# A change to a kernel

A Trainium2 kernel in Tile. Each change is traced through the code before it is run; then its result is given, and at the end why.

## The inputs

From the reference program:

~~~python
D_MODEL = 2048
BATCH = 1
SEQ = 256
DEPTH = 2
CHUNK = 64
EPS = 1e-6
N_EVEN = (DEPTH + 1) // 2
N_ODD = DEPTH // 2
GM_BLOCK = 128
GM_GROUPS = 8
GM_WIDTH = D_MODEL
GM_GROUP_DIM = GM_WIDTH // GM_GROUPS
SSM_D_INNER = D_MODEL
SSM_HEAD_DIM = 64
SSM_HEADS = SSM_D_INNER // SSM_HEAD_DIM
SSM_GROUPS = 4
SSM_HEADS_PER_GROUP = SSM_HEADS // SSM_GROUPS
SSM_STATE = 128
SSM_CONV = 4
SSM_CHUNK = CHUNK
SSM_CONV_DIM = SSM_D_INNER + 2 * SSM_GROUPS * SSM_STATE
EVEN_IN = 2 * GM_WIDTH + SSM_D_INNER + SSM_CONV_DIM + SSM_HEADS
EVEN_MIX = GM_WIDTH + SSM_D_INNER
MLA_HEADS = 16
MLA_Q_RANK = 512
MLA_KV_RANK = 512
MLA_NOPE = 128
MLA_ROPE = 64
MLA_V = 128
MLA_QK = MLA_NOPE + MLA_ROPE
ODD_IN = MLA_Q_RANK + MLA_KV_RANK + MLA_ROPE
ATTN_BLOCK = 128
ROPE_THETA = 10000.0
MAX_OFFSET_CHUNKS = 64
D_FF = 5632
FFN_CONV = 3
kernel_name = "hybrid_gmlp_ssd_mla_convffn"
~~~

The reference program's inputs, by name, type and shape:

~~~text
x: float32 [1, 256, 2048]
positions: int32 [1, 256]
norm_mix: float32 [2, 2048]
norm_ffn: float32 [2, 2048]
norm_final: float32 [2048]
ev_w_in: float32 [1, 2048, 9248]
ev_gm_ln_g: float32 [1, 8, 256]
ev_gm_ln_b: float32 [1, 8, 256]
ev_gm_ws: float32 [1, 8, 128, 128]
ev_gm_bs: float32 [1, 8, 128]
ev_conv_w: float32 [1, 4, 3072]
ev_conv_b: float32 [1, 3072]
ev_dt_bias: float32 [1, 32]
ev_a_log: float32 [1, 32]
ev_d_skip: float32 [1, 32]
ev_ssm_norm_w: float32 [1, 2048]
ev_w_out: float32 [1, 4096, 2048]
od_w_in: float32 [1, 2048, 1088]
od_q_norm: float32 [1, 512]
od_kv_norm: float32 [1, 512]
od_w_uq: float32 [1, 512, 3072]
od_w_ukv: float32 [1, 512, 4096]
od_w_o: float32 [1, 2048, 2048]
ff_w_up: float32 [2, 2048, 11264]
ff_conv_w: float32 [2, 3, 5632]
ff_conv_b: float32 [2, 5632]
ff_w_down: float32 [2, 5632, 2048]
~~~

## The kernel

This version passes the check below.

~~~python
import math
from contextlib import ExitStack
import numpy as np
import concourse.bass as bass
import concourse.tile as tile
from concourse import mybir
from concourse._compat import with_exitstack
F32 = mybir.dt.float32
F32R = mybir.dt.float32r
I32 = mybir.dt.int32
AF = mybir.ActivationFunctionType
ALU = mybir.AluOpType
AX = mybir.AxisListType
P = 128
D = 2048
S = 256
KD = D // P
FF = 5632
KF = FF // P
EPS = 1e-6
ZW = 416
SCALE = 192 ** -0.5
NEG = -1e30
MAGIC = 12582912.0
WARM = 6
TWO_PI = 2.0 * math.pi
C1 = 6.28125
C2 = float(np.float32(np.float32((TWO_PI - C1) * 2 ** 18).astype(np.int64) / 2 ** 18))
C3 = float(np.float32(TWO_PI - C1 - C2))
def stat_stream(w, cols=None, front=0):
    if cols is not None:
        w = w[:, cols]
    k, n = w.shape
    t = w.reshape(k // P, P, n // P, P).transpose(2, 0, 1, 3)
    if front:
        a = t[:front]
        t = np.concatenate([a[:, :-2].reshape(-1, P, P), a[:, -2:].reshape(-1, P, P), t[front:].reshape(-1, P, P)])
    t = t.reshape(-1, 8, P, P)
    return np.ascontiguousarray(t.transpose(0, 2, 1, 3)).reshape(-1, P, 1024)
def mov_stream(w, cw):
    k, n = w.shape
    t = w.reshape(k // 256, 2, P, n // cw, cw).transpose(3, 0, 2, 1, 4)
    return np.ascontiguousarray(t).reshape(-1, P, 2 * cw)
def feat(v):
    return np.ascontiguousarray(v.reshape(-1, P).T)
VEC = {}
def pack_vectors(parts):
    off, cols = 0, []
    for name, a in parts:
        VEC[name] = off
        cols.append(feat(a))
        off += cols[-1].shape[1]
    return np.ascontiguousarray(np.concatenate(cols, 1))
def shape_constants():
    i = np.arange(P)
    ident = np.eye(P)
    tri = (i[:, None] <= i[None, :]).astype(float)
    negm = np.where(i[:, None] <= i[None, :], 0.0, NEG)
    ones = np.ones((P, P))
    m0 = np.where(i[None, :] // 64 <= i[:, None] // 64, 0.0, NEG)
    m1 = np.concatenate([np.zeros((P, P)), m0], 1)
    sign = np.where(i % 64 < 32, 1.0, -1.0)[:, None]
    sel = np.zeros((P, 32))
    for h in range(32):
        sel[h, h] = sel[h + 32, h] = 1.0
    inv = (np.float32(10000.0) ** (-(np.arange(0, 64, 2, dtype=np.float32)) / np.float32(64)))
    invf = np.tile(inv.astype(np.float32), 4)[:, None]
    parts = [("ident", ident), ("tri", tri), ("negm", negm), ("ones", ones), ("mask", np.concatenate([m0, m1], 1)),
             ("sign", sign), ("sel", sel), ("invf", invf)]
    off, offs = 0, {}
    for n, a in parts:
        offs[n] = (off, off + a.shape[1])
        off += a.shape[1]
    return np.concatenate([a for _, a in parts], 1).astype(np.float32), offs
CONST, COFF = shape_constants()
@with_exitstack
def trunk(ctx: ExitStack, tc: tile.TileContext, a, out):
    nc = tc.nc
    V, G, A = nc.vector, nc.gpsimd, nc.scalar
    cp = ctx.enter_context(tc.tile_pool(name="cp", bufs=1))
    wp = ctx.enter_context(tc.tile_pool(name="wp", bufs=3))
    sp = ctx.enter_context(tc.tile_pool(name="sp", bufs=61))
    tp = ctx.enter_context(tc.tile_pool(name="tp", bufs=10))
    mp = ctx.enter_context(tc.tile_pool(name="mp", bufs=4))
    pa = ctx.enter_context(tc.tile_pool(name="pa", bufs=4, space=bass.MemoryType.PSUM))
    pm = ctx.enter_context(tc.tile_pool(name="pm", bufs=4, space=bass.MemoryType.PSUM))
    cnt = [0]
    def nm(s):
        cnt[0] += 1
        return f"{s}_{cnt[0]}"
    def slot(dt=F32):
        return sp.tile([P, 512], dt, tag="s2k", name=nm("s"))
    def tmp(dt=F32):
        return tp.tile([P, S], dt, tag="t1k", name=nm("t"))
    def tiny(shape, tag, bufs=4):
        return mp.tile(shape, F32, tag=tag, name=nm(tag), bufs=bufs)
    pin = tc.keep_in_program_order
    def behind_of(i, first):
        tc.add_manual_dep(i.ins, first.ins.name,
                          mybir.DependencyInfo(mybir.DependencyClass.NoSync, mybir.DependencyReason.DATA),
                          reason="order")
    keep = lambda i: i
    def mm(*args, **kw):
        return nc.tensor.matmul(*args, **kw)
    def tr(*args):
        return nc.tensor.transpose(*args)
    def acc():
        return pa.tile([P, 512], F32, tag="acc", name=nm("acc"))
    def pmis():
        return pm.tile([P, 512], F32, tag="ms", name=nm("ms"))
    seq = []
    def add(name, first=0):
        ap = a[name]
        for u in range(first, ap.shape[0]):
            seq.append((ap, u, ap.shape[2]))
    for u in range(8):
        seq.append((a["z0"], u, a["z0"].shape[2]))
        if u % 4 == 2:
            seq += [(a["bc"], 2 * n + u // 4, 1024) for n in range(2)]
    add("x")
    for n in (4, 2, 5, 3, 6, 7):
        seq += [(a["bc"], 2 * n + i, 1024) for i in range(2)]
    for c in range(4):
        for u in range(8):
            seq.append((a["v"], c * 8 + u, 1024))
        for u in range(8):
            seq.append((a["u"], c * 8 + u, 1024))
    for n in ("z1", "wout", "up0", "down0", "win1", "uv", "qk", "wo", "up1", "down1"):
        add(n)
    AHEAD, LOADS = 2, 3
    ready = []
    raws = []
    xt = []
    st = {"load": 0, "conv": 0, "cur": -1, "pos": 8}
    def load():
        i = st["load"]
        if i >= len(seq):
            return
        st["load"] += 1
        ap, u, wd = seq[i]
        raw = wp.tile([P, 1024], F32, tag="raw", name=nm("raw"), bufs=4)[:, :wd]
        if i == 0:
            for t in range(2):
                nc.sync.dma_start(out=h2[0][:, t * S:(t + 1) * S], in_=a["x0"][0][:, t * S:(t + 1) * S])
                nc.sync.dma_start(out=raw[:, t * ZW:(t + 1) * ZW], in_=ap[u][:, t * ZW:(t + 1) * ZW])
        else:
            nc.sync.dma_start(out=raw, in_=ap[u])
        raws.append(raw)
        if ap is a["z0"] and u:
            nc.sync.dma_start(out=h2[u], in_=a["x0"][u])
        if 11 <= i < 15:
            for q in range(2 * i - 22, 2 * i - 20):
                xt.append(slot())
                pin(nc.sync.dma_start(out=xt[-1], in_=a["xt"][:, q * 512:(q + 1) * 512]))
        if i == 15:
            pin(nc.sync.dma_start(out=con, in_=a["con"]))
        if i == 16:
            pin(nc.sync.dma_start(out=row, in_=a["row"].partition_broadcast(P)))
            pin(nc.sync.dma_start(out=vec[:, KD:], in_=a["vec"][:, KD:]))
    def convert():
        i = st["conv"]
        if i >= len(seq):
            return
        st["conv"] += 1
        raw, wd = raws[i], seq[i][2]
        raws[i] = None
        hi = wp.tile([P, 1024], F32R, tag="hi", name=nm("hi"))
        lo = wp.tile([P, 1024], F32R, tag="lo", name=nm("lo"))
        n = 2 if i < 2 else 1
        for c in range(n):
            q = slice(c * wd // n, (c + 1) * wd // n)
            (pin if 14 <= i < 18 else keep)(A.copy(out=hi[:, q], in_=raw[:, q]))
            V.tensor_tensor(lo[:, q], raw[:, q], hi[:, q].bitcast(F32), op=ALU.subtract)
        ready.append((hi, lo))
    def next_unit():
        st["cur"] += 1
        while st["load"] <= st["cur"] + LOADS and st["load"] < len(seq):
            load()
        while st["conv"] <= st["cur"] + min(AHEAD, st["cur"]) and st["conv"] < len(seq):
            convert()
        u = ready[st["cur"]]
        ready[st["cur"]] = None
        return u
    cur = [None]
    def next_tile():
        if st["pos"] == 8:
            cur[0] = next_unit()
            st["pos"] = 0
        p = st["pos"]
        st["pos"] += 1
        return cur[0][0][:, p * P:(p + 1) * P], cur[0][1][:, p * P:(p + 1) * P]
    bg = []
    def tick():
        while bg:
            try:
                next(bg[0])
                return
            except StopIteration:
                bg.pop(0)
    def flush():
        while bg:
            tick()
    def wstat(kt, xs):
        ps = acc()
        part(ps, kt, xs, 0, kt)
        return ps
    def part(ps, kt, xs, k0, k1):
        for k in range(k0, k1):
            hi, lo = next_tile()
            mm(ps, hi, xs[k], start=(k == 0), stop=False)
            mm(ps[:, :S], lo, xs[k][:, :S], start=False, stop=(k == kt - 1))
            if k % 2 == 1:
                tick()
    def astat(kt, xs, cw, stagger=False):
        pst = [acc(), acc()]
        group = []
        for k in range(0, kt, 2):
            hi, lo = next_unit()
            group += [(k + i, t, hi[:, i * cw:(i + 1) * cw], lo[:, i * cw:(i + 1) * cw]) for i in range(2) for t in range(2)]
            if stagger and kt - 6 <= k < kt - 2:
                continue
            if stagger and k == kt - 2:
                group.sort(key=lambda q: q[1])
            for q, t, wh, wl in group:
                xh = xs[q][:, t * P:(t + 1) * P]
                xl = xs[q][:, S + t * P:S + (t + 1) * P]
                mm(pst[t][:, :cw], xh, wh, start=(q == 0), stop=False)
                mm(pst[t][:, :cw], xh, wl, start=False, stop=False)
                mm(pst[t][:, :cw], xl, wh, start=False, stop=(q == kt - 1))
                tick()
            group = []
        return pst
    def comb(ps, hold=keep, b=None):
        b = tmp() if b is None else b
        hold(A.copy(out=b, in_=ps[:, S:]))
        V.tensor_tensor(b, ps[:, :S], b, op=ALU.add)
        return b
    def split(src, scale=None, dst=None):
        x = slot(F32R) if dst is None else dst
        if scale is None:
            A.copy(out=x[:, :S], in_=src)
            V.tensor_tensor(x[:, S:], src, x[:, :S].bitcast(F32), op=ALU.subtract)
        else:
            A.activation(x[:, :S], src, AF.Identity, bias=0.0, scale=scale)
            V.scalar_tensor_tensor(x[:, S:], src, scale, x[:, :S].bitcast(F32), op0=ALU.mult, op1=ALU.subtract)
        return x
    def newton(y, v, t):
        V.tensor_scalar(y.bitcast(I32), v.bitcast(I32), -0.5, 1597463007.0, op0=ALU.mult, op1=ALU.add)
        for _ in range(3):
            V.tensor_tensor(t, y, y, op=ALU.mult)
            V.scalar_tensor_tensor(t, t, -0.5, v, op0=ALU.mult, op1=ALU.mult)
            V.scalar_tensor_tensor(y, t, 1.5, y, op0=ALU.add, op1=ALU.mult)
    def rsqrt(v, shape, tag):
        y = tiny(shape, tag + "y")
        t = tiny(shape, tag + "t")
        newton(y, v, t)
        return y
    warm = cp.tile([P, 512], mybir.dt.bfloat16, name="warm")
    V.memset(warm, 0.0)
    con = cp.tile([P, CONST.shape[1]], F32, name="con")
    vec = cp.tile([P, a["vec"].shape[1]], F32, name="vec")
    nc.scalar.dma_start(out=vec[:, :KD], in_=a["vec"][:, :KD])
    A.activation(warm[:, :8], warm[:, :8], AF.Exp, bias=0.0, scale=1.0)
    wps = pmis()
    for i in range(WARM):
        mm(wps, warm[:, 128:256], warm, start=True, stop=True)
    h2 = [cp.tile([P, 512], F32, name=f"h{m}") for m in range(KD // 2)]
    h = [h2[m // 2][:, (m % 2) * S:(m % 2 + 1) * S] for m in range(KD)]
    def C(name):
        o = COFF[name]
        return con[:, o[0]:o[1]]
    def vc(name, i):
        o = VEC[name] + i
        return vec[:, o:o + 1]
    ident, ones = C("ident"), C("ones")
    def factor(ss, n):
        rt = token_factor(ss, n)
        return (rt,) + on_all(rt)
    def token_factor(ss, n):
        v = tiny([P, 2], "rv")
        V.tensor_scalar(v, ss, 1.0 / n, EPS, op0=ALU.mult, op1=ALU.add)
        return rsqrt(v, [P, 2], "rn")
    def on_all(rt):
        ps2 = pmis()
        for t in range(2):
            mm(ps2[:, t * P:(t + 1) * P], rt[:, t:t + 1].to_broadcast([P, P]), ident, start=True, stop=True)
        R = mp.tile([P, S], F32, tag="R", name=nm("R"), bufs=2)
        A.copy(out=R, in_=ps2[:, :S])
        return R, ps2[:, :S]
    class Sq:
        def __init__(self):
            self.parts = []
            self.acc = None
        def add(self, src, last=False):
            eng = V if last else G
            q = tmp()
            eng.tensor_tensor(q, src, src, op=ALU.mult)
            if last:
                eng.tensor_tensor(self.acc, self.acc, q, op=ALU.add)
            elif self.acc is None:
                self.acc = mp.tile([P, S], F32, tag="sqacc", name=nm("sqacc"), bufs=1)
                self.parts.append(self.acc)
                eng.tensor_copy(out=self.acc, in_=q)
            else:
                eng.tensor_tensor(self.acc, self.acc, q, op=ALU.add)
        def by_steps(self, n, box, key, wait):
            ps = pmis()
            for t in range(2):
                for i, p in enumerate(self.parts):
                    mm(ps[:, t:t + 1], p[:, t * P:(t + 1) * P], ones[:, :1], start=(i == 0), stop=(i == len(self.parts) - 1))
            rt = token_factor(ps[:, :2], n)
            for _ in range(wait):
                yield
            box[key] = on_all(rt)[0]
            yield
        def spread(self, n):
            ps = pmis()
            for i, p in enumerate(self.parts):
                mm(ps[:, :S], ones, p, start=(i == 0), stop=(i == len(self.parts) - 1))
            R = mp.tile([P, S], F32, tag="R", name=nm("R"), bufs=2)
            v = tmp()
            V.tensor_scalar(v, ps[:, :S], 1.0 / n, EPS, op0=ALU.mult, op1=ALU.add)
            newton(R, v, tmp())
            return R
    def pending(sq, n=D, wait=6, small=False):
        box = {}
        def gen():
            for _ in range(wait):
                yield
            if small:
                yield from sq.by_steps(n, box, "v", 8)
                return
            box["v"] = sq.spread(n)
            yield
        bg.append(gen())
        return box
    class Lazy(list):
        def __init__(self, f):
            self.f, self.got = f, {}
        def __getitem__(self, i):
            if i not in self.got:
                self.got[i] = self.f(i)
            return self.got[i]
    xs = Lazy(lambda m: split(h[m], vc("nm0", m)))
    row = cp.tile([P, 96], F32, name="row")
    selr = cp.tile([P, 32], F32R, name="selr")
    wsT = [slot(), slot()]
    bs = [slot(), slot()]
    rw = [slot(), slot()]
    def small_loads():
        for i in range(2):
            pin(nc.gpsimd.dma_start(out=wsT[i], in_=a["wsT"][:, i * 512:(i + 1) * 512]))
            G.memset(wsT[i].rearrange("p (g i) -> p g i", g=4)[64:, :, :64], 0.0)
            pin(nc.gpsimd.dma_start(out=bs[i], in_=a["bs"][:, i * 512:(i + 1) * 512].partition_broadcast(P)))
            yield
    def rowsums():
        for i in range(2):
            ps = pmis()
            mm(ps, ones, wsT[i], start=True, stop=True)
            A.copy(out=rw[i], in_=ps)
            yield
    cosT = cp.tile([P, S], F32, name="cosT")
    sinT = cp.tile([P, S], F32, name="sinT")
    def rope_tables():
        yield
        pi = tmp(I32)
        nc.sync.dma_start(out=pi, in_=a["pos"].partition_broadcast(P))
        ang = tmp()
        pin(V.tensor_copy(out=ang, in_=pi))
        V.tensor_scalar(ang, ang, C("invf"), None, op0=ALU.mult)
        kk = tmp()
        V.tensor_scalar(kk, ang, 1.0 / TWO_PI, None, op0=ALU.mult)
        V.tensor_scalar(kk, kk, MAGIC, MAGIC, op0=ALU.add, op1=ALU.subtract)
        for c in (C1, C2, C3):
            V.scalar_tensor_tensor(ang, kk, -c, ang, op0=ALU.mult, op1=ALU.add)
        V.tensor_scalar(ang, ang, 3.1415925, -3.1415925, op0=ALU.min, op1=ALU.max)
        yield
        ab = tmp()
        A.activation(ab, ang, AF.Abs, bias=0.0, scale=1.0)
        V.tensor_scalar(ab, ab, -1.0, math.pi / 2, op0=ALU.mult, op1=ALU.add)
        A.activation(sinT, ang, AF.Sin, bias=0.0, scale=C("sign"))
        A.activation(cosT, ab, AF.Sin, bias=0.0, scale=1.0)
        yield
    dtt = cp.tile([P, 2, 32], F32, name="dtt")
    cum = cp.tile([P, 2, 32], F32, name="cum")
    w0 = cp.tile([P, 32], F32, name="w0")
    e1 = cp.tile([P, 32], F32, name="e1")
    cst = cp.tile([P, S], F32R, name="cst")
    def gate_z(pst, c, hold=keep):
        o = []
        for t in range(2):
            gz = slot()
            hold(A.activation(gz[:, :ZW], pst[t][:, :ZW], AF.Silu, bias=0.0, scale=rt[:, t:t + 1]))
            o.append(gz)
        return o
    BEHIND = 4
    pst, psb = [acc(), acc()], [acc(), acc()]
    ss = tiny([P, 2, 4], "xss", 1)
    bu = [None, None]
    def b_step(n, k):
        hi, lo = bu[n]
        o = (k % 8) * P
        mm(psb[n], hi[:, o:o + P], xs[k], start=(k == 0), stop=False)
        mm(psb[n][:, :S], lo[:, o:o + P], xs[k][:, :S], start=False, stop=(k == KD - 1))
    for k in range(KD):
        if k % 2 == 0:
            hi, lo = next_unit()
        o = (k % 2) * ZW
        for t in range(2):
            xh = xs[k][:, t * P:(t + 1) * P]
            xl = xs[k][:, S + t * P:S + (t + 1) * P]
            mm(pst[t][:, :ZW], xh, hi[:, o:o + ZW], start=(k == 0), stop=False)
            mm(pst[t][:, :ZW], xh, lo[:, o:o + ZW], start=False, stop=False)
            mm(pst[t][:, :ZW], xl, hi[:, o:o + ZW], start=False, stop=(k == KD - 1))
        if k >= BEHIND:
            if (k - BEHIND) % 8 == 0:
                bu = [next_unit(), next_unit()]
            for n in range(2):
                b_step(n, k - BEHIND)
    Bm, Cm = [], []
    for g in range(4):
        Bm.append(slot())
    for n in range(2):
        for k in range(KD - BEHIND, KD):
            b_step(n, k)
        comb(psb[n], pin, Bm[n][:, :S])
    def square(i):
        pin(A.activation(xt[i], xt[i], AF.Square, bias=0.0, scale=1.0, accum_out=ss[:, i // 4, i % 4:i % 4 + 1]))
    def squares():
        for i in range(8):
            square(i)
            yield
            yield
    bg.append(squares())
    waiting = [(j, comb(wstat(KD, xs))) for j in range(3)]
    flush()
    sums = tiny([P, 2], "xsum", 1)
    V.tensor_reduce(out=sums, in_=ss, op=ALU.add, axis=AX.X)
    rt, R, _ = factor(sums, D)
    bg.append(small_loads())
    xdt = tiny([P, 2, 32], "xdt", 1)
    for t in range(2):
        V.scalar_tensor_tensor(xdt[:, t, :], pst[t][:, :32], rt[:, t:t + 1], row[:, 0:32], op0=ALU.mult, op1=ALU.add)
    e = tiny([P, 2, 32], "de", 1)
    ea = tiny([P, 32], "ea", 1)
    A.activation(e, xdt, AF.Abs, bias=0.0, scale=1.0)
    A.activation(e, e, AF.Exp, bias=0.0, scale=-1.0)
    pin(A.activation(ea, row[:, 32:64], AF.Exp, bias=0.0, scale=1.0))
    gz0 = gate_z(pst, 0, pin)
    dad = tiny([P, 2, 2, 32], "dad", 1)
    def dt_prep():
        s3 = [P, 2, 32]
        z = tiny(s3, "dz", 1)
        V.tensor_scalar(z, e, 2.0, None, op0=ALU.add)
        V.reciprocal(z, z)
        yield
        V.tensor_tensor(z, z, e, op=ALU.mult)
        z2 = tiny(s3, "dz2", 1)
        V.tensor_tensor(z2, z, z, op=ALU.mult)
        q = tiny(s3, "dq", 1)
        V.tensor_scalar(q, z2, 1.0 / 17.0, None, op0=ALU.mult)
        for n in (15, 13, 11, 9, 7, 5, 3):
            V.scalar_tensor_tensor(q, q, 1.0 / n, z2, op0=ALU.add, op1=ALU.mult)
            if n % 4 == 3:
                yield
        V.scalar_tensor_tensor(q, q, 1.0, z, op0=ALU.add, op1=ALU.mult)
        V.tensor_scalar(z2, xdt, 0.0, None, op0=ALU.max)
        V.scalar_tensor_tensor(dtt, q, 2.0, z2, op0=ALU.mult, op1=ALU.add)
        yield
        for t in range(2):
            for r in range(2):
                V.scalar_tensor_tensor(dad[:, t, r, :], dtt[:, t, :], -1.0, ea, op0=ALU.mult, op1=ALU.mult)
        pin(V.tensor_copy(out=selr, in_=C("sel")))
        pin(V.tensor_scalar(cst[64:], con[64:, :S], 0.0, None, op0=ALU.mult))
        yield
    def dt_sums():
        ps = pmis()
        for t in range(2):
            mm(ps[:, t * 32:(t + 1) * 32], C("tri"), dad[:, t, 0, :], start=True, stop=True)
        mm(ps[:, 64:96], ones, dad[:, 0, 0, :], start=True, stop=True)
        V.tensor_copy(out=cum.rearrange("p a b -> p (a b)"), in_=ps[:, :64])
        A.activation(e1, cum[:, 1, :], AF.Exp, bias=0.0, scale=1.0)
        V.tensor_tensor(w0, ps[:, 64:96], cum[:, 0, :], op=ALU.subtract)
        A.activation(w0, w0, AF.Exp, bias=0.0, scale=1.0)
        V.tensor_tensor(w0, w0, dtt[:, 0, :], op=ALU.mult)
        yield
        ps = pmis()
        for t in range(2):
            mm(ps[:64, t * P:(t + 1) * P], dad[:, t].rearrange("p a b -> p (a b)"), C("tri"), start=True, stop=True)
        A.copy(out=cst[:64], in_=ps[:64, :S])
        V.tensor_tensor(cst[32:64, :], ps[32:64, :S], cst[32:64, :].bitcast(F32), op=ALU.subtract)
        yield
    bg.append(dt_prep())
    def conv_tile(b, wname, n, width, taps, bias):
        o = tmp()
        A.activation(o, b, AF.Identity, bias=bias, scale=taps[width - 1])
        for i in range(1, width):
            V.scalar_tensor_tensor(o[:, i:], b[:, :S - i], taps[width - 1 - i], o[:, i:], op0=ALU.mult, op1=ALU.add)
        return o
    def post(j, b, dst):
        G.tensor_tensor(b, b, R, op=ALU.mult)
        o = conv_tile(b, "cw", j, 4, [vc(f"cw{i}", j) for i in range(4)], vc("cb", j))
        A.activation(dst, o, AF.Silu, bias=0.0, scale=1.0)
    cbs = []
    def cb_gen(g):
        for _ in range(12):
            yield
        ps = pmis()
        B_, C_ = Bm[g][:, :S], Bm[g][:, S:]
        mm(ps[:, :S], B_[:, :P], C_, start=True, stop=True)
        mm(ps[:, S:S + P], B_[:, P:], C_[:, P:], start=True, stop=True)
        t = slot()
        A.copy(out=t[:, :384], in_=ps[:, :384])
        cbs.append(t)
        yield
    xtm = [[None] * 4, [None] * 4]
    def x_transpose(g, tiles):
        for _ in range(10):
            yield
        for t in range(2):
            ps = pmis()
            for i in range(4):
                tr(ps[:, i * P:(i + 1) * P], tiles[i][:, t * P:(t + 1) * P], ident)
            yield
            d = slot()
            (A.copy if t else V.tensor_copy)(out=d, in_=ps)
            xtm[t][g] = d
            yield
    def behind():
        j, b = waiting.pop(0)
        n = j - 16
        if n < 0:
            d = tmp()
            post(j, b, d)
            tiles.append(d)
            if j % 4 == 3:
                bg.append(x_transpose(j // 4, tiles[-4:]))
                if j == 7:
                    bg.append(dt_sums())
                if j == 11:
                    bg.append(rowsums())
        elif n < 4:
            post(j, b, Bm[n][:, :S])
        else:
            post(j, b, Bm[n - 4][:, S:])
            bg.append(cb_gen(n - 4))
    tiles = []
    for j in list(range(3, 16)) + [20, 18, 21, 19, 22, 23]:
        behind()
        waiting.append((j, comb(wstat(KD, xs))))
        if j in (7, 11):
            n = (j - 7) // 4
            post(16 + n, Bm[n][:, :S], Bm[n][:, :S])
    while waiting:
        behind()
    ys = [[None] * 4, [None] * 4]
    def bc3(ap):
        return ap.unsqueeze(2).to_broadcast([P, 8, 64])
    def v3(ap):
        return ap.rearrange("p (h d) -> p h d", h=8)
    def ssd(g):
        cb = cbs[g]
        h0 = 8 * g
        Ms = []
        xdd = slot()
        G.tensor_tensor(v3(xdd), v3(xtm[0][g]), bc3(w0[:, h0:h0 + 8]), op=ALU.mult)
        for t in range(2):
            y = slot()
            G.tensor_tensor(v3(y), v3(xtm[t][g]), bc3(row[:, 64 + h0:64 + h0 + 8]), op=ALU.mult)
            ys[t][g] = y
        psy = None
        for hp in range(4):
            ps = pmis()
            for i in range(2):
                hh = h0 + 2 * hp + i
                mm(ps[:, i * S:(i + 1) * S], selr[:, hh:hh + 1].to_broadcast([P, P]), cst, start=True, stop=True)
            yield
            ar = slot()
            for i in range(2):
                hh = h0 + 2 * hp + i
                for t in range(2):
                    o = i * S + t * P
                    V.scalar_tensor_tensor(ar[:, o:o + P], ps[:, o:o + P], cum[:, t, hh:hh + 1], C("negm"),
                                           op0=ALU.subtract, op1=ALU.add)
            A.activation(ar, ar, AF.Exp, bias=0.0, scale=1.0)
            for i in range(2):
                hh = h0 + 2 * hp + i
                for t in range(2):
                    o = i * S + t * P
                    V.scalar_tensor_tensor(ar[:, o:o + P], ar[:, o:o + P], dtt[:, t, hh:hh + 1],
                                           cb[:, 2 * t * P:2 * t * P + P], op0=ALU.mult, op1=ALU.mult)
            Ms.append(ar)
            yield
            yield
            if hp == 0:
                psy = [pmis(), pmis()]
            for i in range(2):
                e = 2 * hp + i
                for t in range(2):
                    o = i * S + t * P
                    mm(psy[t][:, e * 64:(e + 1) * 64], ar[:, o:o + P], xtm[t][g][:, e * 64:(e + 1) * 64],
                             start=True, stop=True)
            yield
        pso = pmis()
        mm(pso, cb[:, P:2 * P], xdd, start=True, stop=True)
        yield
        for t in range(2):
            V.tensor_tensor(ys[t][g], psy[t], ys[t][g], op=ALU.add)
        V.tensor_tensor(v3(xdd), v3(pso), bc3(e1[:, h0:h0 + 8]), op=ALU.mult)
        G.tensor_tensor(ys[1][g], ys[1][g], xdd, op=ALU.add)
        yield
    ya, late = [], []
    def gated(c, ct, psu, gv):
        j = 4 * c + ct
        g8 = 2 * c + ct // 2
        psg = pmis()
        go = (g8 % 4) * P
        for t in range(2):
            mm(psg[:, t * P:(t + 1) * P], gv[t][:, ct * P:(ct + 1) * P], wsT[g8 // 4][:, go:go + P], start=True, stop=True)
        b2 = tiny([P, P], "b2", 1)
        V.scalar_tensor_tensor(b2, rw[g8 // 4][:, go:go + P], vc("lnb", j), bs[g8 // 4][:, go:go + P],
                               op0=ALU.mult, op1=ALU.add)
        gt = tmp()
        V.scalar_tensor_tensor(gt.rearrange("p (t i) -> p t i", t=2), psg[:, :S].rearrange("p (t i) -> p t i", t=2),
                               vc("lng", j), b2.unsqueeze(1).to_broadcast([P, 2, P]), op0=ALU.mult, op1=ALU.add)
        b = comb(psu)
        G.tensor_tensor(b, b, R, op=ALU.mult)
        A.activation(b, b, AF.Gelu_apprx_tanh, bias=0.0, scale=1.0)
        G.tensor_tensor(b, b, gt, op=ALU.mult)
        ya.append(split(b))
    for c in range(4):
        bg.append(ssd(c))
        pst = astat(KD, xs, 512)
        gv = []
        mv = tiny([P, 4, 2], "mv", 2)
        for t in range(2):
            g_ = slot()
            A.activation(g_, pst[t], AF.Gelu_apprx_tanh, bias=0.0, scale=rt[:, t:t + 1])
            gv.append(g_)
            for i in range(2):
                stt = tiny([P, 6], "bns")
                V.bn_stats(out=stt, in_=g_[:, i * S:(i + 1) * S])
                V.bn_aggr(out=mv[:, 2 * t + i, :], in_=stt)
        vv = tiny([P, 4], "lnv", 2)
        V.tensor_scalar(vv, mv[:, :, 1], EPS, None, op0=ALU.add)
        rs = rsqrt(vv, [P, 4], "ln")
        for t in range(2):
            for i in range(2):
                q = 2 * t + i
                V.tensor_scalar(gv[t][:, i * S:(i + 1) * S], gv[t][:, i * S:(i + 1) * S], mv[:, q, 0:1], rs[:, q:q + 1],
                                op0=ALU.subtract, op1=ALU.mult)
        for ct in range(4):
            psu = wstat(KD, xs)
            if late:
                gated(*late.pop())
            late.append((c, ct, psu, gv))
    gated(*late.pop())
    flush()
    yb = [None] * 16
    def finish_group(g):
        ss = tiny([P, 2], "gss", 2)
        for t in range(2):
            jk = slot()
            A.activation(jk, ys[t][g], AF.Square, bias=0.0, scale=1.0, accum_out=ss[:, t:t + 1])
        V.tensor_scalar(ss, ss, 1.0 / 512, EPS, op0=ALU.mult, op1=ALU.add)
        r = rsqrt(ss, [P, 2], "gn")
        for t in range(2):
            V.tensor_scalar(ys[t][g], ys[t][g], r[:, t:t + 1], None, op0=ALU.mult)
        for _ in range(12 if g < 3 else 6):
            yield
        for i in range(2):
            ps = pmis()
            for k in range(2):
                for t in range(2):
                    tr(ps[:, k * S + t * P:k * S + (t + 1) * P], ys[t][g][:, (2 * i + k) * P:(2 * i + k + 1) * P], ident)
            yield
            for k in range(2):
                j = 4 * g + 2 * i + k
                yb[j] = split(ps[:, k * S:(k + 1) * S], vc("snw", j))
            yield
    for c in range(5):
        gz = gz0 if c == 0 else gate_z(astat(KD, xs, ZW), c)
        lo_, hi_ = max(ZW * c - 32, 0), ZW * c + ZW - 32
        for g in range(lo_ // 512, (hi_ - 1) // 512 + 1):
            s0, s1 = max(lo_, g * 512), min(hi_, g * 512 + 512)
            o = s0 - (ZW * c - 32)
            for t in range(2):
                yv = ys[t][g][:, s0 - g * 512:s1 - g * 512]
                (G if t else V).tensor_tensor(yv, yv, gz[t][:, o:o + s1 - s0], op=ALU.mult)
            if s1 == g * 512 + 512:
                bg.append(finish_group(g))
    def residual(kt, xin, wname, front=0):
        sq = Sq()
        nxt = []
        early = []
        for m in range(front):
            early.append(acc())
            part(early[m], kt, xin, 0, kt - 2)
        if front:
            flush()
        for m in range(KD):
            if m < front:
                ps = early[m]
                part(ps, kt, xin, kt - 2, kt)
            else:
                ps = wstat(kt, xin)
            if m == 0:
                flush()
            V.tensor_tensor(h[m], ps[:, :S], h[m], op=ALU.add)
            V.tensor_tensor(h[m], ps[:, S:], h[m], op=ALU.add)
            nxt.append(split(h[m], vc(wname, m)))
            sq.add(h[m], m == KD - 1)
        return nxt, sq
    def mix_in(i):
        if i < 16:
            return ya[i]
        while yb[i - 16] is None:
            tick()
        return yb[i - 16]
    def ffn(xs, sq, lay):
        box = pending(sq)
        act = []
        for j in range(KF):
            psg = wstat(KD, xs)
            psv = wstat(KD, xs)
            if j == 0:
                flush()
                R = box["v"]
                if lay == 0:
                    bg.append(rope_tables())
            b = comb(psg)
            G.tensor_tensor(b, b, R, op=ALU.mult)
            o = conv_tile(b, "fw", j, 3, [vc(f"fw{lay}{i}", j) for i in range(3)], vc(f"fb{lay}", j))
            A.activation(o, o, AF.Gelu_apprx_tanh, bias=0.0, scale=1.0)
            G.tensor_tensor(o, o, R, op=ALU.mult)
            v = comb(psv)
            V.tensor_tensor(o, o, v, op=ALU.mult)
            act.append(split(o))
        return act
    xs, sq = residual(32, Lazy(mix_in), "nf0")
    xs, sq = residual(KF, ffn(xs, sq, 0), "nm1")
    box = pending(sq, wait=5, small=True)
    ckv, cq, sk, sqq = [], [], Sq(), Sq()
    kr = slot()[:, :S]
    krope = slot()
    G.memset(krope[64:, :S], 0.0)
    G.memset(krope[:64, S:], 0.0)
    def scaled(ps, d):
        b = comb(ps)
        G.tensor_tensor(d, b, box["v"], op=ALU.mult)
    def normed(tiles, s, wname, dst, wait):
        for _ in range(wait):
            yield
        yield from s.by_steps(512, box, wname, 8)
        R2 = box[wname]
        for i in range(4):
            V.tensor_tensor(tiles[i][:, S:], tiles[i][:, :S], R2, op=ALU.mult)
            yield
            dst.append(split(tiles[i][:, S:], vc(wname, i)))
            yield
    def roped(x, o):
        G.tensor_tensor(o, x, cosT, op=ALU.mult)
        t = tmp()
        for i, q in enumerate((0, 64, 32, 96)):
            d = q ^ 32
            (V if i < 2 else G).tensor_tensor(t[d:d + 32], x[q:q + 32], sinT[q:q + 32], op=ALU.mult)
        V.tensor_tensor(o, o, t, op=ALU.add)
    ckvn, cqn = [], []
    def latent_out(i, ps):
        if i == 4:
            scaled(ps, kr)
            ro = tmp()
            roped(kr, ro)
            for e in range(2):
                A.copy(out=krope[e * 64:(e + 1) * 64, e * S:(e + 1) * S], in_=ro[e * 64:(e + 1) * 64])
            return
        tiles, s = (ckv, sk) if i < 4 else (cq, sqq)
        tiles.append(slot())
        scaled(ps, tiles[-1][:, :S])
        last = len(tiles) == 4
        s.add(tiles[-1][:, :S], last)
        if last:
            bg.append(normed(tiles, s, *(("kvn", ckvn, 6) if i < 4 else ("qn", cqn, 8))))
    held = None
    for i in range(9):
        ps = wstat(KD, xs)
        if i == 1:
            flush()
        if held is not None:
            latent_out(*held)
        held = (i, ps)
    latent_out(*held)
    vt = [[], []]
    for c in range(4):
        pst = astat(4, ckvn, 512)
        for t in range(2):
            d = slot()
            (A.copy if t else V.tensor_copy)(out=d, in_=pst[t])
            vt[t].append(d)
    flush()
    ox = [None] * 16
    HALF = ((0, P), (P, S))
    def scores(hh, qr, qn, kk):
        ps = pmis()
        r0 = (hh % 2) * S
        for t, (o, n) in enumerate(HALF):
            mm(ps[:, o:o + n], qn[:, t * P:(t + 1) * P], kk[:, :n], start=True, stop=False)
            mm(ps[:, o:o + n], qr[:, t * P:(t + 1) * P], krope[:, r0:r0 + n], start=False, stop=True)
        sc = slot()
        V.tensor_tensor(sc[:, :384], ps[:, :384], C("mask"), op=ALU.add)
        mx = tiny([P, 2], "mx")
        sm = tiny([P, 2], "sm")
        for t, (o, n) in enumerate(HALF):
            V.tensor_reduce(out=mx[:, t:t + 1], in_=sc[:, o:o + n], op=ALU.max, axis=AX.X)
        V.tensor_scalar(mx, mx, -SCALE, None, op0=ALU.mult)
        for t, (o, n) in enumerate(HALF):
            A.activation(sc[:, o:o + n], sc[:, o:o + n], AF.Exp, bias=mx[:, t:t + 1], scale=SCALE, accum_out=sm[:, t:t + 1])
        V.reciprocal(sm, sm)
        for t, (o, n) in enumerate(HALF):
            V.tensor_scalar(sc[:, o:o + n], sc[:, o:o + n], sm[:, t:t + 1], None, op0=ALU.mult)
        return sc
    def turn(sc):
        pt = pmis()
        for i in range(3):
            tr(pt[:, i * P:(i + 1) * P], sc[:, i * P:(i + 1) * P], ident)
        A.copy(out=sc[:, :384], in_=pt[:, :384])
    def values(hh, sc):
        po = pmis()
        vh = [vt[t][hh // 4][:, (hh % 4) * P:(hh % 4 + 1) * P] for t in range(2)]
        mm(po[:, :P], vh[0], sc[:, :P], start=True, stop=True)
        mm(po[:, P:S], vh[0], sc[:, P:S], start=True, stop=False)
        mm(po[:, P:S], vh[1], sc[:, S:384], start=False, stop=True)
        ox[hh] = split(po[:, :S])
    pair = {}
    def step(kind, j):
        if not 0 <= j < 8:
            return
        p = pair[j]
        for e in range(2):
            hh = 2 * j + e
            if kind == "s":
                p["sc"].append(scores(hh, p["qr"], p["q"][e], p["k"][e]))
            elif kind == "v":
                values(hh, p["sc"][e])
        if kind == "v":
            del pair[j]
    def fm(xin):
        ps = wstat(4, xin)
        d = slot()[:, :S]
        A.copy(out=d, in_=ps[:, S:])
        V.tensor_tensor(d, ps[:, :S], d, op=ALU.add)
        return d
    for j in range(8):
        pair[j] = p = {"sc": [], "q": [], "k": []}
        xr = comb(wstat(4, cqn))
        if j > 1:
            turn(pair[j - 2]["sc"][1])
        p["q"].append(fm(cqn))
        step("s", j - 1)
        p["qr"] = slot()[:, :S]
        roped(xr, p["qr"])
        p["q"].append(fm(cqn))
        step("v", j - 2)
        p["k"].append(fm(ckvn))
        p["k"].append(fm(ckvn))
        if j:
            turn(pair[j - 1]["sc"][0])
    def drain():
        yield
        turn(pair[6]["sc"][1])
        yield
        step("s", 7)
        yield
        yield
        step("v", 6)
        for _ in range(7):
            yield
        turn(pair[7]["sc"][0])
        yield
        yield
        turn(pair[7]["sc"][1])
        for _ in range(5):
            yield
        step("v", 7)
        yield
    bg.append(drain())
    xs, sq = residual(16, ox, "nf1", front=3)
    act = ffn(xs, sq, 1)
    ht = [[], []]
    nw = []
    def by_token():
        for c in range(4):
            nw.append(slot())
            pin(nc.gpsimd.dma_start(out=nw[c], in_=a["nfin"][:, c * 512:(c + 1) * 512].partition_broadcast(P)))
            for t in range(2):
                ps = pmis()
                for i in range(4):
                    tr(ps[:, i * P:(i + 1) * P], h[4 * c + i][:, t * P:(t + 1) * P], ident)
                yield
                ht[t].append(slot())
                A.copy(out=ht[t][c], in_=ps)
                yield
    bg.append(by_token())
    ss = [tiny([P, 4], f"fss{t}", 1) for t in range(2)]
    ps3 = [tiny([P, 1], f"fps{t}", 1) for t in range(2)]
    def store(t, c, o):
        (nc.gpsimd if t and c == 1 else nc.sync).dma_start(out=out[4 * t + c], in_=o)
    for c in range(4):
        last = c == 3
        pst = astat(KF, act, 512, last)
        if c == 0:
            flush()
        for t in range(2):
            o = ht[t][c]
            total = V.tensor_tensor(o, pst[t], o, op=ALU.add)
            jk = slot()
            A.activation(jk, o, AF.Square, bias=0.0, scale=1.0, accum_out=ss[t][:, c:c + 1])
            if last:
                ow = slot()
                V.tensor_tensor(ow, o, nw[c], op=ALU.mult)
                ht[t][c] = ow
            else:
                G.tensor_tensor(o, o, nw[c], op=ALU.mult)
            if c == 2:
                V.tensor_tensor(ps3[t], ss[t][:, 0:1], ss[t][:, 1:2], op=ALU.add)
                V.tensor_tensor(ps3[t], ps3[t], ss[t][:, 2:3], op=ALU.add)
                V.tensor_scalar(ps3[t], ps3[t], 0.5 / D, 0.5 * EPS, op0=ALU.mult, op1=ALU.add)
    for t in range(2):
        hv, y, u = (tiny([P, 1], f"f{q}{t}") for q in "hyu")
        V.scalar_tensor_tensor(hv, ss[t][:, 3:4], 0.5 / D, ps3[t], op0=ALU.mult, op1=ALU.add)
        V.tensor_scalar(y.bitcast(I32), hv.bitcast(I32), -0.5, 1593268703.0 - 2.0 ** 31, op0=ALU.mult, op1=ALU.add)
        for _ in range(3):
            V.scalar_tensor_tensor(u, y, y, hv, op0=ALU.mult, op1=ALU.mult)
            V.scalar_tensor_tensor(y, u, 1.5, y, op0=ALU.subtract, op1=ALU.mult)
        for c in (0, 1, 2, 3):
            o = ht[t][c]
            if c == 1 or (c == 0 and t == 0):
                A.activation(o, o, AF.Identity, bias=0.0, scale=y)
            else:
                i = V.tensor_scalar(o, o, y, None, op0=ALU.mult)
                if t == 0:
                    behind_of(i, total)
            store(t, c, o)
def kernel(x, positions, norm_mix, norm_ffn, norm_final,
           ev_w_in, ev_gm_ln_g, ev_gm_ln_b, ev_gm_ws, ev_gm_bs,
           ev_conv_w, ev_conv_b, ev_dt_bias, ev_a_log, ev_d_skip, ev_ssm_norm_w, ev_w_out,
           od_w_in, od_q_norm, od_kv_norm, od_w_uq, od_w_ukv, od_w_o,
           ff_w_up, ff_conv_w, ff_conv_b, ff_w_down):
    import concourse.bacc as bacc
    from concourse.bass_utils import run_bass_kernel_spmd
    ar = np.arange
    f = {k: np.asarray(v) for k, v in locals().items() if hasattr(v, "shape")}
    w = f["ev_w_in"][0]
    u0, v0, z0, b0 = 0, 2048, 4096, 6144
    dt0 = b0 + 3072
    zdt = np.concatenate([w[:, dt0:dt0 + 32], w[:, z0:z0 + 2048]], 1)
    zs = mov_stream(zdt, ZW)
    wi = f["od_w_in"][0]
    krc = np.concatenate([ar(1024, 1088), ar(1024, 1088)])
    win_cols = np.concatenate([ar(512, 1024), krc, ar(0, 512)])
    ukv = f["od_w_ukv"][0]
    vcols = np.concatenate([ar(256 * h + 128, 256 * h + 256) for h in range(16)])
    qkcols = []
    for j in range(8):
        for h in (2 * j, 2 * j + 1):
            qkcols.append(ar(192 * h + 128, 192 * h + 192))
        for h in (2 * j, 2 * j + 1):
            qkcols.append(ar(192 * h, 192 * h + 128))
        for h in (2 * j, 2 * j + 1):
            qkcols.append(3072 + ar(256 * h, 256 * h + 128))
    qkcols = np.concatenate(qkcols)
    upc = np.concatenate([np.concatenate([ar(P * j, P * j + P), FF + ar(P * j, P * j + P)]) for j in range(KF)])
    parts = [("nm0", f["norm_mix"][0]), ("nm1", f["norm_mix"][1]), ("nf0", f["norm_ffn"][0]), ("nf1", f["norm_ffn"][1]),
             ("nfin", f["norm_final"]), ("cb", f["ev_conv_b"][0]), ("snw", f["ev_ssm_norm_w"][0]),
             ("qn", f["od_q_norm"][0]), ("kvn", f["od_kv_norm"][0]),
             ("lng", f["ev_gm_ln_g"][0].reshape(-1)), ("lnb", f["ev_gm_ln_b"][0].reshape(-1))]
    parts += [(f"cw{i}", f["ev_conv_w"][0, i]) for i in range(4)]
    for lay in range(2):
        parts += [(f"fw{lay}{i}", f["ff_conv_w"][lay, i]) for i in range(3)]
        parts += [(f"fb{lay}", f["ff_conv_b"][lay])]
    arrays = {
        "x0": np.ascontiguousarray(f["x"][0].T.reshape(8, 2, P, S).transpose(0, 2, 1, 3)).reshape(8, P, 512),
        "xt": np.ascontiguousarray(f["x"][0].reshape(2, P, D).transpose(1, 0, 2)).reshape(P, 2 * D),
        "pos": np.ascontiguousarray(f["positions"].reshape(1, S)),
        "vec": pack_vectors(parts),
        "con": CONST,
        "row": np.ascontiguousarray(np.concatenate([f["ev_dt_bias"], f["ev_a_log"], f["ev_d_skip"]], 1)),
        "wsT": np.ascontiguousarray(f["ev_gm_ws"][0].transpose(2, 0, 1)).reshape(P, 1024),
        "bs": np.ascontiguousarray(f["ev_gm_bs"][0].reshape(1, 1024)),
        "nfin": np.ascontiguousarray(f["norm_final"].reshape(1, D)),
        "z0": zs[:8], "z1": zs[8:],
        "bc": stat_stream(w, ar(b0 + 2048, b0 + 3072)),
        "x": stat_stream(w, ar(b0, b0 + 2048)),
        "v": mov_stream(w[:, v0:v0 + 2048], 512),
        "u": stat_stream(w, ar(u0, u0 + 2048)),
        "wout": stat_stream(f["ev_w_out"][0]),
        "win1": stat_stream(wi, win_cols),
        "uv": mov_stream(ukv[:, vcols], 512),
        "qk": stat_stream(np.concatenate([f["od_w_uq"][0], ukv], 1), qkcols),
        "wo": stat_stream(f["od_w_o"][0], front=3),
    }
    for lay in range(2):
        arrays[f"up{lay}"] = stat_stream(f["ff_w_up"][lay], upc)
        arrays[f"down{lay}"] = mov_stream(f["ff_w_down"][1], 512) if lay else stat_stream(f["ff_w_down"][0])
    nc = bacc.Bacc("TRN2", target_bir_lowering=False, num_devices=1)
    aps = {k: nc.dram_tensor("in_" + k, v.shape, mybir.dt.from_np(v.dtype), kind="ExternalInput").ap()
           for k, v in arrays.items()}
    o = nc.dram_tensor("out_h", (8, P, 512), F32, kind="ExternalOutput").ap()
    with tile.TileContext(nc) as tc:
        trunk(tc, aps, o)
    r = run_bass_kernel_spmd(nc, [{"in_" + k: v for k, v in arrays.items()}], core_ids=[0])
    t = np.asarray(r.results[0]["out_h"]).reshape(2, 4, P, 512)
    return np.ascontiguousarray(t.transpose(0, 2, 1, 3)).reshape(1, S, D)
~~~

## The check

Each version is built for the chip and then run in the instruction-level simulator with its race detector on. The run must end, and the outputs must be finite and agree with the reference within bounds. A version can fail by a data race, a semaphore race, a deadlock, NaN or inf, wrong values, a read of memory that it has not written, or a refusal by the build. The simulator fills memory that was never written with NaN and refuses most reads of bytes that still belong to an earlier tile. Tile gives a tile its slot at its first write; tiles of one tag take their slots in the order in which the code first writes them, while other ready work may be reordered; a deadlock over slots is found when the kernel is built. The race detector takes semaphore waits and drains, with what follows from them, as order. Queue order serves between TensorE's matmuls and transposes, except in the row-tile case below; on another engine it does not order a compute instruction's write after an earlier compute instruction's read, whatever the distance. It also counts as data races, when nothing orders them, two engines on one PSUM bank and 32-partition quadrant, reads included; two matmuls from different row tiles of one tiling mode into one bank and quadrant; and two Pool instructions in which different Q7 cores both read or both write the same 16 partitions, the cores being counted from each operand's start partition. A wait on an engine's compute instruction covers its earlier compute instructions. Most reads of SBUF or PSUM bytes last written under another tensor's name are refused, padding included.

## Change 1, to the kernel above

~~~diff
--- before.py
+++ after.py
@@ -402,9 +402,26 @@
         o = (k % 8) * P
         mm(psb[n], hi[:, o:o + P], xs[k], start=(k == 0), stop=False)
         mm(psb[n][:, :S], lo[:, o:o + P], xs[k][:, :S], start=False, stop=(k == KD - 1))
+    Bm, Cm = [], []
+    for g in range(4):
+        Bm.append(slot())
+    def b_steps(ks):
+        for k in ks:
+            if k % 8 == 0:
+                bu[:] = [next_unit(), next_unit()]
+            for n in range(2):
+                b_step(n, k)
+    FAST = {12: (8, 9, 10), 13: (11, 12, 13), 14: (14, 15)}
     for k in range(KD):
+        if k == KD - 2:
+            b_steps(FAST[k])
+            for n in range(2):
+                comb(psb[n], pin, Bm[n][:, :S])
         if k % 2 == 0:
             hi, lo = next_unit()
+        if k >= 8:
+            for q in range(k, min(k + 3, KD)):
+                xs[q]
         o = (k % 2) * ZW
         for t in range(2):
             xh = xs[k][:, t * P:(t + 1) * P]
@@ -412,18 +429,8 @@
             mm(pst[t][:, :ZW], xh, hi[:, o:o + ZW], start=(k == 0), stop=False)
             mm(pst[t][:, :ZW], xh, lo[:, o:o + ZW], start=False, stop=False)
             mm(pst[t][:, :ZW], xl, hi[:, o:o + ZW], start=False, stop=(k == KD - 1))
-        if k >= BEHIND:
-            if (k - BEHIND) % 8 == 0:
-                bu = [next_unit(), next_unit()]
-            for n in range(2):
-                b_step(n, k - BEHIND)
-    Bm, Cm = [], []
-    for g in range(4):
-        Bm.append(slot())
-    for n in range(2):
-        for k in range(KD - BEHIND, KD):
-            b_step(n, k)
-        comb(psb[n], pin, Bm[n][:, :S])
+        if BEHIND <= k < KD - 2:
+            b_steps(FAST.get(k, (k - BEHIND,)))
     def square(i):
         pin(A.activation(xt[i], xt[i], AF.Square, bias=0.0, scale=1.0, accum_out=ss[:, i // 4, i % 4:i % 4 + 1]))
     def squares():
@@ -490,7 +497,6 @@
         A.copy(out=cst[:64], in_=ps[:64, :S])
         V.tensor_tensor(cst[32:64, :], ps[32:64, :S], cst[32:64, :].bitcast(F32), op=ALU.subtract)
         yield
-    bg.append(dt_prep())
     def conv_tile(b, wname, n, width, taps, bias):
         o = tmp()
         A.activation(o, b, AF.Identity, bias=bias, scale=taps[width - 1])
@@ -503,7 +509,7 @@
         A.activation(dst, o, AF.Silu, bias=0.0, scale=1.0)
     cbs = []
     def cb_gen(g):
-        for _ in range(12):
+        for _ in range(12 if g < 2 else 2):
             yield
         ps = pmis()
         B_, C_ = Bm[g][:, :S], Bm[g][:, S:]
@@ -535,15 +541,14 @@
             tiles.append(d)
             if j % 4 == 3:
                 bg.append(x_transpose(j // 4, tiles[-4:]))
-                if j == 7:
-                    bg.append(dt_sums())
-                if j == 11:
-                    bg.append(rowsums())
+                if j < 12:
+                    bg.append((dt_prep, dt_sums, rowsums)[j // 4]())
         elif n < 4:
             post(j, b, Bm[n][:, :S])
         else:
             post(j, b, Bm[n - 4][:, S:])
-            bg.append(cb_gen(n - 4))
+            if n < 6:
+                bg.append(cb_gen(n - 4))
     tiles = []
     for j in list(range(3, 16)) + [20, 18, 21, 19, 22, 23]:
         behind()
@@ -630,6 +635,8 @@
         ya.append(split(b))
     for c in range(4):
         bg.append(ssd(c))
+        if c == 0:
+            bg.extend(cb_gen(g) for g in (2, 3))
         pst = astat(KD, xs, 512)
         gv = []
         mv = tiny([P, 4, 2], "mv", 2)
~~~

### Trace

1. The hunks, in order.
   - Hunk 1: `Bm` is created before the z loop; a new `b_steps(ks)` fetches units into `bu`; a `FAST` table is added; at `k == 14` the last B steps and both `comb` calls come before `next_unit()`; from `k >= 8`, `xs[k..k+2]` are made early. It touches tags `s2k`, `hi`, `lo`, `raw` and `acc`.
   - Hunk 2: the old trailing B steps and `comb` calls go; `b_steps` runs for k = 4..13.
   - Hunk 3: `bg.append(dt_prep())` goes.
   - Hunk 4: `cb_gen` waits 2 ticks for g = 2, 3.
   - Hunk 5: `dt_prep`, `dt_sums`, `rowsums` are queued at j = 3, 7, 11; `cb_gen` only for n = 4, 5.
   - Hunk 6: `cb_gen(2)` and `cb_gen(3)` are queued behind `ssd(0)`.

2. Does the unit stream still match its consumers? `seq` begins z0[0], z0[1], z0[2], bc0, bc2, z0[3], z0[4], z0[5], z0[6], bc1, bc3, z0[7], then x: indices 0 to 11, then 12 on. New fetches: k=0, 2, 4 take indices 0, 1, 2. At k=4, `b_steps((0,))` has 0 % 8 == 0 and takes 3 and 4. k=6, 8, 10, 12 take 5, 6, 7, 8. At k=12, `FAST[12]` starts with 8 and takes 9 and 10. k=14 takes 11 (z0[7]), after `b_steps((14, 15))`, which fetches nothing. Every unit meets its own consumer.

3. Does the B accumulation cover each k once? k=4..11 give steps 0..7; k=12 gives 8, 9, 10; k=13 gives 11, 12, 13; k=14 gives 14, 15. That is 16 steps, `start` at 0 and `stop` at 15. `o = (k % 8) * P` selects tiles 0..7 of each 1024-wide unit, and `bu[:] =` mutates the list `b_step` closes over. The groups in `psb[0]`, `psb[1]` and `pst` are separate `acc` tiles, each [128, 512] fp32 and so one 2 KiB bank. The Trainium skill's PSUM page warns of a second group's first matmul clearing the bits of an open group in the same bank and quadrant; here no bank is shared. The values agree.

4. Can an early `xs[q]` read an h2 tile whose DMA is not yet issued? `split(h[q])` reads `h2[q // 2]`, and for u > 0 `load()` issues that DMA together with z0[u]. `next_unit` loads up to `cur + 3`. At k=8, cur = 6 and indices through 9 are loaded; `xs[8..10]` need h2[4] and h2[5], indices 6 and 7. At k=10, `xs[12]` needs h2[6], index 8, already loaded. At k=12, `next_unit` runs first with cur = 8 and loads index 11, hence h2[7]; only then is `xs[14]` made. `xs[15]` comes at k=13. At k=14 both operands already exist. The line `hi, lo = next_unit()` above the prefetch closes this; the margin is exactly zero units.

5. Can three `hi`/`lo` slots lock up? Index 11 reuses the slot of index 8, last read by the k=13 matmuls. Index 12 reuses that of index 9, last read by step 15. Index 12 is converted in code at k=12, before the `xs[15]` split at k=13 that step 15 needs. Is this a cycle? The conversion and the split carry different tags, and the split's own ScalarE instruction is not pinned, so the ready split may go ahead. Index 13 waits for index 10, whose last reads are also step 15 and which come before the `next_unit` that converts 13. No cycle.

6. Do the earlier pinned `comb` copies create one? First writes in `s2k` now run: xt[0], xt[1], xs[14], xt[2..5], xs[15], Bm[0], Bm[1], xt[6], xt[7]. Bm[0] waits for step 15, which needs xs[15] and indices 9 and 10; their hi slots come from indices 6 and 7, last read at k=9 and k=11. Nothing there needs xt[6] or xt[7]. The pinned conversions 14 and later come after the combs in code. Slots in use are about 16 + 8 + 2, far below 61. It closes.

7. Is `psb` recycled safely? The four `acc` buffers hold `pst` and `psb`. The first `wstat` afterwards takes a freed `psb` slot; `comb` reads it on ScalarE and VectorE, and Tile derives the waits between matmul, copy and add. Those reads are in banks that z0[7]'s matmuls do not write.

8. Does moving `dt_prep` starve its readers? `tick` spends one tick per yield, 8 per `wstat(KD)`. Iteration j pops j - 3, so j=6 queues `x_transpose(0)` (14 ticks) and `dt_prep` (1 + 4 + 1 + 1 = 7). By j=8 the 24 ticks cover all 21. At j=10, `x_transpose(1)` and `dt_sums` take 16 ticks, done by j=11. FIFO order puts `dad`, `dtt`, `selr` and `cst[64:]` before `dt_sums`, and `cum`, `w0`, `e1` before `ssd(0)`. Its inputs `e`, `xdt`, `ea` have single-use tags, and no trunk-level name `e` is rebound in between.

9. `rowsums` is queued at j=14 behind `x_transpose(2)`: 16 ticks, done at j=15. `gated` first reads `rw` at ct = 1 of c = 0. It closes.

10. Does moving `x_transpose` relative to `dt_prep` lengthen `tmp` lives? `x_transpose(0)` starts at j=6 with `small_loads` already spent, and `x_transpose(1)` at j=10 with an empty list. The four held tiles per group end within two iterations, as before, so the ten `t1k` buffers see the same load.

11. Are `cbs` indexed correctly? Pops 20 and 21 queue `cb_gen(0)` and `cb_gen(1)`; 22 and 23 only post Bm[2] and Bm[3]. Then `ssd(0)`, `cb_gen(2)`, `cb_gen(3)`. Before c = 0, `cb_gen(1)` has 8 ticks left; `ssd(0)` uses 18, the two short generators 3 each: 8 + 18 + 6 = 32, exactly the 32 ticks of `astat(KD)`. Even without that, FIFO keeps the appends in order 0, 1, 2, 3 ahead of `ssd(1)`. The writes of Bm[2] and Bm[3] are emitted in `while waiting: behind()` earlier. `extend` evaluates each `cb_gen(g)` with its own g.

12. `pm` has four buffers. `ssd(0)` holds two `psy` plus one `ps` or `pso`; `cb_gen(2)` starts after its last reads are emitted. Bm[2] simply lives a little longer in `s2k`, with room to spare.

13. Weighing: no fault was met. The riskiest new access is the early split of `h[14]` and `h[15]`, closed by `next_unit()` at k=12 loading index 11 before the prefetch. Forecast: the version passes.

Verdict before the run: it passes the check (chance of passing: 90 in 100).

### Result

The version passed the check. It also gave the right result on a Trainium2 chip.

## Why change 1 passed

A near version read memory that it had not written, or went out of bounds:

~~~text
RuntimeError: Attempt to read data for sbuf tensor h0_89 (id: 9) accessed memory that's uninitialized
~~~

From that version to this one:

~~~diff
--- before.py
+++ after.py
@@ -414,6 +414,4 @@
     FAST = {12: (8, 9, 10), 13: (11, 12, 13), 14: (14, 15)}
     for k in range(KD):
-        for q in (k, k + 1, k + 2 if k == KD - 3 else k):
-            xs[min(q, KD - 1)]
         if k == KD - 2:
             b_steps(FAST[k])
@@ -422,4 +420,7 @@
         if k % 2 == 0:
             hi, lo = next_unit()
+        if k >= 8:
+            for q in range(k, min(k + 3, KD)):
+                xs[q]
         o = (k % 2) * ZW
         for t in range(2):
~~~

The place that could most easily have broken is the early making of `xs[q]`. `xs` is lazy: `xs[q]` runs `split(h[q], ...)`, which reads `h2[q // 2]`. That tile is filled only by the DMA that `load()` issues along with the matching z0 unit, and `load()` runs inside `next_unit()`.

The near version put its prefetch at the top of the loop. At k = 0 it made `xs[0]` and `xs[1]` before any `next_unit()`, so the code read `h2[0]` (named `h0`) before the code that writes it. The message names `h0_89` as uninitialized. Counting the loads, k = 0 is the only trip where that version runs ahead.

The passing version prefetches after `hi, lo = next_unit()` and only `if k >= 8`. At k < 8 each `xs[k]` is made by its first use, after the fetch. The tightest trip is k = 12: `next_unit()` sets `cur` to 8 and loads through index 11, which brings z0[7] and `h2[7]`; `xs[14]` then reads it. Placed above that line, the same read would have met an unloaded tile (not run).

The deciding rule comes from the code and the message: a read must follow, in the order written, the write that fills the tile.

The trace in hindsight. Step 4 decided it: it named `hi, lo = next_unit()` standing above the prefetch as the closing line and found the margin at k = 12 to be zero. It did not walk k = 0, the trip on which the near version failed; there the same line, with `k >= 8`, holds. One detail of step 11 is false, without consequence: the first half of `Bm[2]` (tile 18) is written in the `for` loop, on the trip that makes tile 22, and not in `while waiting: behind()`; it still comes before `cb_gen(2)`. The recount agrees for units, slots and ticks, including the 8 + 18 + 6 = 32 ticks of step 11. The pass settles, for the simulator's check, the slot-cycle doubts of steps 5 and 6; step 5 leaned on the split being free to go ahead of a waiting conversion.

To carry over. When a change makes a lazily built operand earlier, find the call that issues the load of its source, and check on the first trip and on the tightest later trip that this call comes first in the code.
